# A change to a kernel

A Trainium2 kernel in Tile. Each change is traced through the code before it is run; then its result is given, and at the end why.

## The inputs

From the reference program:

~~~python
D_MODEL = 1024
BATCH = 1
SEQ = 512
DEPTH = 1
D_MIX = 2 * D_MODEL
N_GROUPS_MIX = 4
GROUP_W = D_MIX // N_GROUPS_MIX
HEAD_DIM = 64
Q_BLOCK = 128
EPS = 1e-6
NEG_INF = -1e30
TINY = 1e-30
FOX_HEADS = GROUP_W // HEAD_DIM
FOX_F_BIAS_INIT = 2.0
SSM_HEADS = GROUP_W // HEAD_DIM
SSM_STATE = 128
SSM_GROUPS = 2
SSM_CONV = 4
SSM_CHUNK = 128
SSM_CONV_DIM = GROUP_W + 2 * SSM_GROUPS * SSM_STATE
DT_MIN = 1e-3
DT_MAX = 1e-1
NSA_HEADS = GROUP_W // HEAD_DIM
NSA_KV_HEADS = 2
NSA_REP = NSA_HEADS // NSA_KV_HEADS
NSA_KV_W = NSA_KV_HEADS * HEAD_DIM
CMP_BLOCK = 32
CMP_STRIDE = 16
CMP_HIDDEN = 2 * HEAD_DIM
SEL_BLOCK = 64
SEL_TOPK = 16
WINDOW = 512
SEL_FORCE = 1e9
MEM_TOKENS = 256
MEM_HEADS = 4
MEM_HEAD_DIM = GROUP_W // MEM_HEADS
REL_BUCKETS = 32
REL_MAX_DIST = 128
FOX_COLS = 4 * GROUP_W + FOX_HEADS
SSM_COLS = GROUP_W + SSM_CONV_DIM + SSM_HEADS
NSA_COLS = 2 * GROUP_W + 6 * NSA_KV_W + 3 * NSA_HEADS
MEM_COLS = 2 * GROUP_W
_drawn_inputs = setup_inputs
def setup_inputs(seed: int = 0) -> dict:
    key = jax.random.key(seed)
    ks = jax.random.split(key, 20)
    f32 = jnp.float32
    def nrm(k, shape, scale):
        return scale * jax.random.normal(k, shape, f32)
    dt = jnp.exp(jax.random.uniform(ks[7], (DEPTH, SSM_HEADS), f32, math.log(DT_MIN), math.log(DT_MAX)))
    return {
        'x': nrm(ks[0], (BATCH, SEQ, D_MODEL), 1.0),
        'mem': nrm(ks[1], (BATCH, MEM_TOKENS, D_MODEL), 1.0),
        'norm_g': 1.0 + nrm(ks[2], (DEPTH, D_MODEL), 0.02),
        'w_in': nrm(ks[3], (DEPTH, D_MODEL, IN_COLS), D_MODEL ** -0.5),
        'fox_f_bias': FOX_F_BIAS_INIT + nrm(ks[4], (DEPTH, FOX_HEADS), 0.5),
        'ssm_conv_w': nrm(ks[5], (DEPTH, SSM_CONV, SSM_CONV_DIM), SSM_CONV ** -0.5),
        'ssm_conv_b': nrm(ks[6], (DEPTH, SSM_CONV_DIM), 0.02),
        'ssm_dt_bias': dt + jnp.log(-jnp.expm1(-dt)),
        'ssm_a_log': jnp.log(jax.random.uniform(ks[8], (DEPTH, SSM_HEADS), f32, 1.0, 16.0)),
        'ssm_d': 1.0 + nrm(ks[9], (DEPTH, SSM_HEADS), 0.1),
        'ssm_norm_g': 1.0 + nrm(ks[10], (DEPTH, GROUP_W), 0.02),
        'nsa_cmp_pe': nrm(ks[11], (DEPTH, 2, CMP_BLOCK, HEAD_DIM), 0.02),
        'nsa_cmp_w1': nrm(ks[12], (DEPTH, 2, CMP_BLOCK * HEAD_DIM, CMP_HIDDEN), (CMP_BLOCK * HEAD_DIM) ** -0.5),
        'nsa_cmp_w2': nrm(ks[13], (DEPTH, 2, CMP_HIDDEN, HEAD_DIM), CMP_HIDDEN ** -0.5),
        'rel_bias_table': nrm(ks[14], (REL_BUCKETS, NSA_HEADS), 0.5),
        'mem_norm_g': 1.0 + nrm(ks[15], (DEPTH, D_MODEL), 0.02),
        'w_mem_kv': nrm(ks[16], (DEPTH, D_MODEL, 2 * GROUP_W), D_MODEL ** -0.5),
        'w_out': nrm(ks[17], (DEPTH, D_MIX, D_MODEL), D_MIX ** -0.5),
        'final_norm_g': 1.0 + nrm(ks[18], (D_MODEL,), 0.02),
    }
def setup_inputs(seed=0):
    import zlib
    import numpy as np
    out = dict(_drawn_inputs(seed))
    spreads = {}
    factors = {'norm_g': 4.187,
     'ssm_conv_b': 30.344,
     'ssm_norm_g': 47.416,
     'nsa_cmp_pe': 37.022,
     'rel_bias_table': 3.498,
     'mem_norm_g': 8.0,
     'final_norm_g': 8.477,
     'ssm_d': 8.0}
    for name, (base, spread) in spreads.items():
        noise = np.random.default_rng([zlib.crc32(name.encode()), seed]).standard_normal(out[name].shape)
        drawn = base * np.exp(spread * noise) if base else spread * noise
        out[name] = __import__('jax').numpy.asarray(drawn.astype(out[name].dtype))
    for name, factor in factors.items():
        out[name] = (out[name] * factor).astype(out[name].dtype)
    return out
~~~

## The kernel

This version passes the check below. Parts that the changes do not touch are left out, as marked.

~~~python
import math
from contextlib import ExitStack
import numpy as np
import concourse.bass as bass
import concourse.tile as tile
from concourse import mybir
from concourse._compat import with_exitstack
FT = mybir.dt.float32
FR = mybir.dt.float32r
BF = mybir.dt.bfloat16
AF = mybir.ActivationFunctionType
OP = mybir.AluOpType
S, D, M = 512, 1024, 256
KT = D // 128
BIG = 1e30
EPS = 1e-6
BTW = 528
RVW = 656
# ... lines 19 to 24 stand in the diff
    + [("fq", 0), ("fk", 0), ("fq", 1), ("fk", 1), ("fg", 0), ("fq", 2), ("fk", 2), ("fg", 1),
       ("fq", 3), ("fk", 3), ("fg", 2), ("fg", 3)]
    + [("mk", 0), ("mq", 0), ("mk", 1), ("mq", 1), ("mk", 2), ("mg", 0), ("mk", 3)] + [("mv", i) for i in range(4)]
    + [("mq", 2), ("mg", 1), ("mq", 3), ("mg", 2), ("mg", 3)]
    + [("kc", 0), ("vc", 0), ("ks", 0), ("kw", 0), ("nq", 0)]
    + [("nq", 1), ("ng", 0), ("wo0", 0), ("wo0", 1), ("wo0", 2), ("wo0", 3), ("nq", 2),
       ("ng", 1), ("wo3", 0), ("wo3", 1), ("nq", 3), ("ng", 2)]
# ... lines 32 to 36 left out
class Sched:
    def __init__(self, ready):
# ... lines 39 to 41 left out
        self.clock = 0.0
        self.vec = 0.0
        self.spent = 0.0
    def add(self, key, gen):
        self.todo.append((key, gen))
    def fill(self, force=False):
        if not self.todo or not (force or self.ready(self.todo[0][0])):
            return False
        key, gen = self.todo[0]
        try:
            c = next(gen)
            self.clock += c
            self.spent += c
        except StopIteration:
            self.todo.pop(0)
            self.done.add(key)
        return True
    def need(self, key):
        while key not in self.done:
            self.fill(True)
    def wait(self, lat):
        t = self.clock + lat
# ... lines 64 to 69 stand in the diff
        return self.vec + lat
    def pipeline(self, steps, stages, depth, weight, quota):
        n = len(stages)
        at = [0] * n
        due = {}
        total = sum(weight(x) for x in steps)
        base, seen = self.spent, 0.0
        while at[-1] < len(steps):
            best = None
            for k in range(n - 1, -1, -1):
                i = at[k]
                if i >= len(steps) or (k and i >= at[k - 1]) or (k == 0 and i - at[-1] >= depth):
                    continue
                t = due.get((k, i), 0.0)
                if t <= self.clock:
                    best = (t, k, i)
                    break
                if best is None or t < best[0]:
                    best = (t, k, i)
            t, k, i = best
            if t > self.clock:
                if self.fill():
                    continue
                self.clock = t
            if k == 0:
                while self.spent - base < quota * seen / total and self.fill():
                    pass
                seen += weight(steps[i])
            r = stages[k](steps[i])
            due[k + 1, i] = self.ran(*r)
            at[k] += 1
@with_exitstack
def block_kernel(ctx, tc, I, out, dbg=None):
    nc = tc.nc
    V, A, P, T = nc.vector, nc.scalar, nc.gpsimd, nc.tensor
    NG = 50
    sb = ctx.enter_context(tc.tile_pool(name="sb", bufs=1))
    ps = ctx.enter_context(tc.tile_pool(name="ps", bufs=8, space=bass.MemoryType.PSUM))
    dr = ctx.enter_context(tc.tile_pool(name="dr", bufs=1, space=bass.MemoryType.DRAM))
    ctx.enter_context(tc.manual_schedule())
    def G(name, dt=FT, w=512, p=128):
        return sb.tile([p, w], dt, name=name, tag="g", bufs=NG)
    def B4(name, shape, dt=FT):
        return sb.tile(shape, dt, name=name, tag="b4", bufs=8)
    def C1(name, shape, dt=FT):
        return sb.tile(shape, dt, name=name)
    def SM(name, w):
        return sb.tile([128, w], FT, name=name, tag="sm", bufs=20)
    def MD(name, w):
        return sb.tile([128, w], FT, name=name, tag="md", bufs=6)
    def PS(name):
        return ps.tile([128, 512], FT, name=name, tag="ps", bufs=8)
    raw, wh, wl, state = {}, {}, {}, {"load": 0, "split": 0, "next": 0}
    def load(n):
# ... lines 124 to 130 stand in the diff
            i = state["split"]
# ... lines 132 to 139 stand in the diff
        i = state["next"]
        assert ORDER[i] == key, (ORDER[i], key)
        state["next"] += 1
        split(i + 3)
        load(i + 5)
        return wh.pop(i), wl.pop(i)
    vec = C1("vec", [128, 120])
    nc.sync.dma_start(out=vec, in_=I["vec"])
    xt = [G(f"xt{k}") for k in range(KT)]
    for k in range(KT):
        nc.sync.dma_start(out=xt[k], in_=I["xT"][:, k, :])
        if k in (0, 2, 5):
            load({0: 1, 2: 2, 5: 3}[k])
    xn = [B4("xn", [128, D]) for t in range(4)]
    for t in range(4):
        nc.sync.dma_start(out=xn[t], in_=I["xn"][t])
    cst = C1("cst", [128, 788])
    nc.sync.dma_start(out=cst, in_=I["cst"])
    ident, U, cmask, ind = cst[:, 0:128], cst[:, 128:256], cst[:, 256:768], cst[:, 768:776]
    m4, cgi = cst[0:64, 776:780], cst[0:64, 780:788]
    v_ng, v_mg = vec[:, 0:8], vec[:, 8:16]
    v_cw, v_cb = vec[:, 16:48], vec[:, 48:56]
    v_d, v_sg = vec[:, 56:60], vec[:, 60:64]
    v_pe = vec[:, 64:96]
    v_fd, v_al = vec[:, 96:112], vec[:, 112:120]
    ones = C1("ones", [128, 128])
    V.memset(ones, 1.0)
    nhalf = C1("nhalf", [128, 8])
    V.memset(nhalf, -0.5)
    def rsq(src, n, scale, name, r=None):
        v = SM(name + "v", n)
        V.tensor_scalar(out=v, in0=src, scalar1=scale, scalar2=EPS, op0=OP.mult, op1=OP.add)
        r = SM(name + "r", n) if r is None else r
        P.tensor_tensor(out=r, in0=v, in1=nhalf[:, :n], op=OP.pow)
# ... lines 174 to 184 left out
    pw = PS("pw")
    for i in range(WARM):
        T.matmul(pw, warm[:, :128], warm, start=True, stop=True)
    s4f = G("s4")
    P.memset(s4f, 0.0)
    fv = [G(f"fv{t}") for t in range(4)]
    nv = C1("nv", [128, 4, 296])
    uh, ul, hh, hl = [], [], [], []
    for k in range(KT):
        uh.append(G("uh", FR))
        A.activation(uh[k], xt[k], AF.Copy, scale=v_ng[:, k:k + 1])
# ... lines 196 to 203 stand in the diff
        for t in range(4):
            A.activation(xn[t], xn[t], AF.Square, accum_out=ss[:, t:t + 1])
        rsq(ss, 4, 1.0 / D, "rx", rx)
    def proj_b(name, n, per, width):
        pb = [PS("pb") for t in range(4)]
        for i in range(n):
            h_, l_ = get((name, i))
# ... lines 211 to 213 left out
            for x, w_ in (("h", h_), ("l", l_)):
                if name == "bv" and i == 2 and x == "l":
                    norm_x()
                for k in ks_:
                    cs = slice((k - i * per) * width, (k - i * per + 1) * width)
                    for t in range(4):
                        tk = slice(t * 128, (t + 1) * 128)
# ... lines 221 to 226 left out
    def norm_x():
        pr = PS("pr")
        bcast_rows(pr, rx, 4)
        for k in range(KT + 2):
            if k < KT:
                V.scalar_tensor_tensor(out=xt[k], in0=xt[k], scalar=v_ng[:, k:k + 1], in1=pr, op0=OP.mult, op1=OP.mult)
                hh.append(G("hh", FR))
                A.activation(hh[k], xt[k], AF.Copy)
            if k > 1:
                hl.append(G("hl", FR))
                (P if k % 2 else V).tensor_tensor(out=hl[k - 2], in0=xt[k - 2], in1=hh[k - 2].bitcast(FT), op=OP.subtract)
    def scaled(t, out_, in_):
        if t % 2:
            A.activation(out_, in_, AF.Copy, scale=rx[:, t:t + 1])
# ... lines 241 to 246 left out
    for i in range(4):
        nc.sync.dma_start(out=mt[i].rearrange("p (k m) -> p k m", k=2), in_=I["memT"][:, 2 * i:2 * i + 2, :])
    mn = [B4("mn", [128, D]) for _ in range(2)]
    for t in range(2):
        nc.sync.dma_start(out=mn[t], in_=I["mn"][t])
# ... lines 252 to 255 left out
    def ready(key):
        return not key[0].startswith("wo") or (int(key[0][2]), 3) in o_hl
    bg = Sched(ready)
    R = {}
    def tile_a(key, sink, h=None, width=512):
        h_, l_ = get(key)
        p = PS("pj")
        hi, lo = h if h else (hh, hl)
        for k in range(KT):
            cs = slice(k * 128, (k + 1) * 128)
            three(p[:, :width], (h_[:, cs], l_[:, cs]), (hi[k], lo[k]), k == 0, k == KT - 1, width)
            yield 3 * 0.43 * width
        sink(p[:, :width], key)
    def s_split(scale, width=512):
        def sink(p, key):
            if width == 512:
                hi, lo = G("qh", FR), G("ql", FR)
            else:
                t = G("qh", FR)
                hi, lo = t[:, :width], t[:, width:2 * width]
            if scale == 1.0:
                A.copy(out=hi, in_=p)
                V.tensor_tensor(out=lo, in0=p, in1=hi.bitcast(FT), op=OP.subtract)
            else:
                A.activation(hi, p, AF.Copy, scale=scale)
                V.scalar_tensor_tensor(out=lo, in0=p, scalar=scale, in1=hi.bitcast(FT), op0=OP.mult, op1=OP.subtract)
# ... lines 282 to 287 stand in the diff
            x, y = slice(64 * a, 64 * a + 64), slice(64 - 64 * a, 128 - 64 * a)
            A.activation(L[a][x], p[x], AF.Copy, scale=-0.125)
        for a in range(2):
            x, y = slice(64 * a, 64 * a + 64), slice(64 - 64 * a, 128 - 64 * a)
            V.scalar_tensor_tensor(out=L[a][y], in0=p[x], scalar=-0.125, in1=L[a][x].bitcast(FT),
                                   op0=OP.mult, op1=OP.subtract)
    def split_k(p, Rs, lo, cs, scale):
        for a in range(2):
            x, y = slice(64 * a, 64 * a + 64), slice(64 - 64 * a, 128 - 64 * a)
            A.activation(Rs[a][x, cs], p[x], AF.Copy, scale=scale)
        for a in range(2):
            x, y = slice(64 * a, 64 * a + 64), slice(64 - 64 * a, 128 - 64 * a)
            V.scalar_tensor_tensor(out=lo[x, cs], in0=p[x], scalar=scale, in1=Rs[a][x, cs].bitcast(FT),
# ... lines 301 to 306 stand in the diff
    def qk(p, L, Rs, lo, a, qs, cs):
        hs = slice(64 * a, 64 * a + 64)
        T.matmul(p, L[a][:, qs], Rs[a][:, cs], start=True, stop=False)
        T.matmul(p, L[a][hs, qs], lo[hs, cs], start=False, stop=True)
    def s_fq(p, key):
        s_q(p, key)
        M = [G("M", FR) for _ in range(2)]
        for a in range(2):
            x, y = slice(64 * a, 64 * a + 64), slice(64 - 64 * a, 128 - 64 * a)
            h = 2 * key[1] + a
            A.activation(M[a][x], p[x], AF.Copy, scale=-0.125)
# ... lines 318 to 323 stand in the diff
            A.activation(Rs[a][x], p[x], AF.Copy)
            V.tensor_copy(out=lo[a][y], in_=cr[y].bitcast(FT))
        for a in range(2):
            x, y = slice(64 * a, 64 * a + 64), slice(64 - 64 * a, 128 - 64 * a)
            V.tensor_copy(out=Rs[a][y], in_=p[x])
# ... lines 329 to 334 stand in the diff
        R[key] = g
    def put_o(mixer, j, o):
        hi, lo = G("oh", FR), G("ol", FR)
        A.copy(out=hi, in_=o)
        P.tensor_tensor(out=lo, in0=o, in1=hi.bitcast(FT), op=OP.subtract)
        o_hl[mixer, j] = (hi, lo)
    acc = []
    def load_acc():
        for t in range(4):
            acc.append(sb.tile([128, D], FT, name="acc", tag="b4", bufs=8))
            nc.sync.dma_start(out=acc[t], in_=I["xn"][t])
    fin = {}
    def finish(t, cc):
        if not fin:
            fin["g"] = B4("fgn", [128, D])
            nc.sync.dma_start(out=fin["g"], in_=I["fng"])
            for u in range(4):
                fin[u] = SM("fs", 4)
        cs = slice(cc * 256, (cc + 1) * 256)
        a = acc[t]
        sq = G("sq", FT, 256)
        A.activation(sq, a[:, cs], AF.Square, accum_out=fin[t][:, cc:cc + 1])
        if cc < 3:
            P.tensor_tensor(out=a[:, cs], in0=a[:, cs], in1=fin["g"][:, cs], op=OP.mult)
        else:
            s1 = SM("s1", 1)
            V.tensor_reduce(out=s1, in_=fin[t], axis=mybir.AxisListType.X, op=OP.add)
            r = rsq(s1, 1, 1.0 / D, "rf")
# ... lines 363 to 365 left out
            A.activation(a[:, 512:1024], a[:, 512:1024], AF.Copy, scale=r)
            nc.sync.dma_start(out=out[t][:, 512:1024], in_=a[:, 512:1024])
    def out_proj(mixer, cc):
        h_, l_ = get((f"wo{mixer}", cc))
        if not acc:
            load_acc()
        for t in range(4):
            p = PS("po")
            for f in range(4):
                hi, lo = o_hl[mixer, t if mixer == 1 else f]
                tk = slice(f * 128, (f + 1) * 128) if mixer == 1 else slice(t * 128, (t + 1) * 128)
                cs = slice(f * 256, (f + 1) * 256)
# ... lines 378 to 383 stand in the diff
    adders = {
        "fq": lambda k: tile_a(k, s_fq),
        "fk": lambda k: tile_a(k, s_fk),
        "fg": lambda k: tile_a(k, s_gate),
        "nq": lambda k: tile_a(k, s_q),
        "ng": lambda k: tile_a(k, s_gate),
        "z": lambda k: tile_a(k, s_gate),
        "mq": lambda k: tile_a(k, s_split(-(128 ** -0.5))),
        "mg": lambda k: tile_a(k, s_gate),
# ... lines 393 to 397 left out
    sp = C1("sp", [128, 4, 16])
    dA = C1("dA", [128, 32])
    gat = C1("gat", [128, 4, 24])
    def smalls():
        y = SM("y", 64).rearrange("p (t c) -> p t c", t=4)
        V.tensor_tensor(out=y, in0=nv[:, :, 256:272], in1=v_fd[:, None, :].to_broadcast([128, 4, 16]), op=OP.add)
        V.tensor_scalar(out=y[:, :, 0:8], in0=y[:, :, 0:8], scalar1=-1.0, scalar2=None, op0=OP.mult)
        e = SM("e", 64).rearrange("p (t c) -> p t c", t=4)
        V.scalar_tensor_tensor(out=e, in0=y, scalar=-1.0, in1=y, op0=OP.mult, op1=OP.max)
        A.activation(e, e, AF.Exp, scale=-1.0)
        z = SM("z", 64).rearrange("p (t c) -> p t c", t=4)
        V.tensor_scalar(out=z, in0=e, scalar1=2.0, scalar2=None, op0=OP.add)
        V.reciprocal(z, z)
        V.tensor_tensor(out=z, in0=z, in1=e, op=OP.mult)
        z2 = SM("z2", 64).rearrange("p (t c) -> p t c", t=4)
        V.tensor_tensor(out=z2, in0=z, in1=z, op=OP.mult)
        V.tensor_scalar(out=e, in0=z2, scalar1=1.0 / 17, scalar2=None, op0=OP.mult)
        for n in (15, 13, 11, 9, 7, 5, 3):
            V.scalar_tensor_tensor(out=e, in0=e, scalar=1.0 / n, in1=z2, op0=OP.add, op1=OP.mult)
        V.scalar_tensor_tensor(out=e, in0=e, scalar=1.0, in1=z, op0=OP.add, op1=OP.mult)
        V.tensor_scalar(out=y, in0=y, scalar1=0.0, scalar2=None, op0=OP.max)
        V.scalar_tensor_tensor(out=sp, in0=e, scalar=2.0, in1=y, op0=OP.mult, op1=OP.add)
# ... lines 420 to 423 left out
        V.scalar_tensor_tensor(out=dA.rearrange("p (t h) -> p t h", t=4), in0=sp[:, :, 8:16], scalar=-1.0,
                               in1=ea[:, None, :].to_broadcast([128, 4, 8]), op0=OP.mult, op1=OP.mult)
        A.activation(gat, nv[:, :, 272:296], AF.Tanh, scale=0.5)
        V.tensor_scalar(out=gat, in0=gat, scalar1=1.0, scalar2=0.5, op0=OP.add, op1=OP.mult)
    def fox_bias():
        s4 = s4f.rearrange("p (t c) -> p t c", t=4)
        p = PS("pd")
        for t in range(4):
            for u in range(t + 1):
                T.matmul(p[:, t * 128:(t + 1) * 128], s4[:, u, :], U if u == t else ones, start=u == 0, stop=u == t)
        cr = G("cr", FR)
        A.activation(cr, p, AF.Copy, scale=-1.0)
        for r in (slice(32, 64), slice(96, 128)):
            V.scalar_tensor_tensor(out=cr[r], in0=p[r], scalar=-1.0, in1=cr[r].bitcast(FT),
                                   op0=OP.mult, op1=OP.subtract)
        return cr
    def softmax_neg(p, w, mask, nm, sm_, name):
        t = G(name, FT, w) if w > 64 else SM(name, w)
        V.tensor_tensor_reduce(out=t, in0=p, in1=mask, scale=1.0, scalar=BIG / 10, op0=OP.add, op1=OP.min, accum_out=nm)
        A.activation(t, t, AF.Exp, scale=-1.0, bias=nm, accum_out=sm_)
# ... lines 444 to 451 left out
    def transposes(blocks, pts):
        i = 0
        while i < len(blocks):
            n = min(4, len(blocks) - i)
            p = PS("pT")
            for k in range(n):
                T.transpose(p[:, k * 128:(k + 1) * 128], blocks[i + k], ident)
            pt = G("pt", FT, n * 128)
# ... lines 460 to 463 left out
    def fox():
        st = {}
        def s1(s):
            j, b = s
            if b == 0:
                bg.need(("fk", j))
            if b >= 2 and j < 3:
                bg.need((("fq", "fk")[b - 2], j + 1))
            L, Ms = R["fq", j]
            Rs, lo = R["fk", j]
            w = (b + 1) * 128
            qs = slice(b * 128, (b + 1) * 128)
            nm, sm_ = SM("nm", 2), SM("sm", 2)
            pr = []
            for a in range(2):
                p = PS("pS")
                T.matmul(p[:, :w], L[a][:, qs], Rs[a][:, :w], start=True, stop=False)
                T.matmul(p[:, :w], Ms[a][:, qs], lo[a][:, :w], start=False, stop=True)
                pr.append(softmax_neg(p[:, :w], w, cmask[:, 512 - w:], nm[:, a:a + 1], sm_[:, a:a + 1], "pF"))
            rs = SM("rs", 2)
            V.reciprocal(rs, sm_)
# ... lines 485 to 498 stand in the diff
            if b == 0:
                st["o"] = PS("pO")
            o = st["o"]
            for k in range(b + 1):
                for a in range(2):
                    T.matmul(o[64 * a:64 * a + 64, b * 128:(b + 1) * 128],
# ... lines 505 to 511 stand in the diff
            if b == 3:
                bg.need(("fg", j))
                of = G("of")
                V.scalar_tensor_tensor(out=of, in0=o, scalar=0.5, in1=R.pop(("fg", j)), op0=OP.mult, op1=OP.mult)
# ... lines 516 to 522 stand in the diff
    oneh = B4("oneh", [33, RVW])
    nc.sync.dma_start(out=oneh, in_=I["onehot"])
    tb = C1("tb", [33, 8])
    nc.sync.dma_start(out=tb[0:32], in_=I["rel"])
    V.memset(tb[32:33], -BIG)
    w2 = C1("w2", [128, 2, 64])
    nc.sync.dma_start(out=w2, in_=I["w2"])
    w1 = []
    def load_w1():
        for j in range(2):
            w1.append([B4("w1", [128, 8, 128]) for _ in range(2)])
            for h in range(2):
                nc.sync.dma_start(out=w1[j][h], in_=I["w1"][j, :, h * 8:(h + 1) * 8, :])
    def rel_bias():
        sbv = G("rvs", FT, 512), G("rvt", FT, 512)
        for i in range(2):
            p = PS("prv")
            cs = slice(i * 328, (i + 1) * 328)
            T.matmul(p[:8, :328], tb, oneh[:, cs], start=True, stop=True)
            A.activation(sbv[i][:8, :328], p[:8, :328], AF.Copy, scale=-1.0)
# ... lines 543 to 546 left out
                nc.sync.dma_start(out=rows[j][a], in_=bass.AP(tensor=src.tensor, offset=src.offset,
                                                              ap=[[0, 128], [1, RVW]]))
            yield 0
    def bias_tile(j):
        t = B4("bt", [128, 2, BTW])
        for a in range(2):
            src = rows[j][a]
# ... lines 554 to 564 stand in the diff
        x = B4("xst", [128, 2, 512])
        V.tensor_copy(out=x[0:64, 0, :], in_=t[0:64])
        V.tensor_copy(out=x[64:128, 1, 0:511], in_=t[64:128, 1:512])
        nc.sync.dma_start(out=x[64:128, 0, 0:511], in_=t[0:64, 1:512])
        nc.sync.dma_start(out=x[0:64, 1, :], in_=t[64:128, :])
        xst[key[0]] = x
    def compress():
# ... lines 572 to 578 stand in the diff
            x = xst.pop(nm)
            xp.append(B4("xp", [128, 16, 64]))
            P.memset(xp[j][:, :, 62:64], 0.0)
            for c2 in range(2):
                for g in range(2):
                    P.tensor_tensor(
                        out=xp[j][:, c2 * 8:(c2 + 1) * 8, g * 31:(g + 1) * 31],
# ... lines 586 to 588 left out
        bg.wait(7000)
        p = PS("pcm")
# ... lines 591 to 596 left out
        V.scalar_tensor_tensor(out=th, in0=th, scalar=1.0, in1=p[:, :128], op0=OP.add, op1=OP.mult)
        bg.clock += 4400
        bg.wait(2500)
        p = PS("pct")
        T.transpose(p[:, :128], th, ident)
        tt = MD("tt", 128)
        V.tensor_copy(out=tt, in_=p[:, :128])
        bg.wait(2000)
        ps_ = [tt[:, 0:62], tt[:, 64:126]]
# ... lines 606 to 612 stand in the diff
        A.activation(vcm[0:31], q[:31, :128], AF.Copy, scale=0.5)
    def nsa():
        st, bts = {}, {}
        def s1(s):
            j, b, a = s
            if b == 0 and a == 0:
                bg.need(("nq", j))
                if j == 0:
                    bg.need(("kw", 0))
                    bg.need(("nq", 0))
                    bts[0] = bias_tile(0)
                if j < 3:
                    bts[j + 1] = bias_tile(j + 1)
            if b == 2 and j < 3:
                bg.need(("nq", j + 1))
            bt = bts[j]
            L = R["nq", j]
            Rw, low = R["kw", 0]
            w = (b + 1) * 128
# ... lines 632 to 649 stand in the diff
            tw = softmax_neg(p2[:, :w], w, bt[:, a, 512 - w:512], nm[:, 2:3], sm_[:, 2:3], "pN")
            V.tensor_scalar(out=rs, in0=sm_, scalar1=1e-30, scalar2=None, op0=OP.max)
            V.reciprocal(rs, rs)
            gc = a * 4 + j
            V.tensor_tensor(out=rs, in0=rs, in1=gat[:, b, gc:gc + 17:8], op=OP.mult)
            pcp = SM("pcp", 32)
            V.memset(pcp, 0.0) if nc_ < 32 else None
            V.tensor_scalar(out=pcp[:, :nc_], in0=tc_, scalar1=rs[:, 0:1], scalar2=None, op0=OP.mult)
# ... lines 658 to 664 stand in the diff
            pts = []
            blocks = [t[:, k * 128:(k + 1) * 128] for t in (ts, tw) for k in range(b + 1)]
            transposes(blocks, pts)
            p = PS("pT")
            T.transpose(p[:32, :128], pcp, ident)
# ... lines 670 to 676 stand in the diff
                return 0, 0, 0
            if b == 0:
                st["o"] = PS("pO")
            o = st["o"]
            pa = [st.pop((j, b, x)) for x in range(2)]
            os_ = [o[64 * x:64 * x + 64, b * 128:(b + 1) * 128] for x in range(2)]
            for x in range(2):
                T.matmul(os_[x], vcm[:, x * 64:(x + 1) * 64], pa[x][1][:32], start=True, stop=False)
            for br in range(2):
                for k in range(b + 1):
                    for x in range(2):
# ... lines 688 to 694 stand in the diff
                return 0, 0, 0
            o = st.pop(("e", s))
            if b == 3:
                bg.need(("ng", j))
                of = G("of")
                V.scalar_tensor_tensor(out=of, in0=o, scalar=0.5, in1=R.pop(("ng", j)), op0=OP.mult, op1=OP.mult)
# ... lines 701 to 710 stand in the diff
        V.memset(cb[:, 0:3], 0.0)
        A.copy(out=cb[:, 3:515], in_=p)
        A.activation(y, p, AF.Identity, scale=cwh[:, i * 4 + 3:i * 4 + 4], bias=cbh[:, i:i + 1])
        for k in range(3):
            V.scalar_tensor_tensor(out=y, in0=cb[:, k:k + 512], scalar=cwh[:, i * 4 + k:i * 4 + k + 1], in1=y,
                                   op0=OP.mult, op1=OP.add)
        th = G("th")
        A.activation(th, y, AF.Tanh)
        V.scalar_tensor_tensor(out=y, in0=th, scalar=1.0, in1=y, op0=OP.add, op1=OP.mult)
        xs[i] = y
    cwh = C1("cwh", [128, 32])
    V.tensor_scalar(out=cwh, in0=v_cw, scalar1=0.5, scalar2=None, op0=OP.mult)
    cbh = C1("cbh", [128, 8])
    V.tensor_scalar(out=cbh, in0=v_cb, scalar1=0.5, scalar2=None, op0=OP.mult)
    umask = C1("umask", [128, 128])
    V.tensor_scalar(out=umask, in0=U, scalar1=BIG, scalar2=-BIG, op0=OP.mult, op1=OP.add)
    def ssm_pre():
        pa = PS("pa")
        T.matmul(pa[:, 0:32], U, dA, start=True, stop=True)
        T.matmul(pa[:, 32:64], ones, dA, start=True, stop=True)
        nacs, dte, decR = (C1(n, [128, 32]) for n in ("nacs", "dte", "decR"))
        V.tensor_scalar(out=nacs, in0=pa[:, 0:32], scalar1=-1.0, scalar2=None, op0=OP.mult)
        V.tensor_tensor(out=dte, in0=pa[:, 32:64], in1=nacs, op=OP.add)
# ... lines 734 to 736 left out
        V.tensor_copy(out=dA2[:, 0:32], in_=dA)
        V.tensor_copy(out=dA2[:, 32:64], in_=dA)
        bg.wait(1000)
        pa = PS("pa")
        T.matmul(pa[:64, :128], dA2, U, start=True, stop=True)
        ar = sb.tile([64, 128], FR, name="ar", tag="md", bufs=6)
        A.copy(out=ar, in_=pa[:64, :128])
        V.tensor_tensor(out=ar[32:64], in0=pa[32:64, :128], in1=ar[32:64].bitcast(FT), op=OP.subtract)
        bd = G("bd", FR)
        V.tensor_tensor(out=bd[:64].rearrange("p (i l) -> p i l", i=4),
                        in0=ar.bitcast(FT)[:, None, :].to_broadcast([64, 4, 128]),
                        in1=m4[:, :, None].to_broadcast([64, 4, 128]), op=OP.mult)
        cgs = B4("cgs", [64, 8, 128], FR)
        V.tensor_copy(out=cgs, in_=cgi[:, :, None].to_broadcast([64, 8, 128]))
        return nacs, dte, decR, bd, cgs
    def ssm():
        bg.need(("z", 3))
# ... lines 754 to 756 left out
        V.tensor_copy(out=dtv.rearrange("p (t h) -> p t h", t=4), in_=sp[:, :, 8:16])
        prev = None
        st = {}
        def s1(c):
            ck = slice(c * 128, (c + 1) * 128)
            prs = []
            for g in range(2):
                pr = PS("pR")
                T.matmul(pr, cgs[:, c * 2 + g, :], bd[:64], start=True, stop=True)
                prs.append(pr)
            pg = PS("pG")
            for g in range(2):
                T.matmul(pg[:, g * 128:(g + 1) * 128], xs[4 + g][:, ck], xs[6 + g][:, ck], start=True, stop=True)
            pt = PS("pX")
            for j in range(4):
                T.transpose(pt[:, j * 128:(j + 1) * 128], xs[j][:, ck], ident)
            if c < 3:
                pb_ = PS("pB")
# ... lines 775 to 791 left out
            if c < 3:
                bt = G("bt", FT, 256)
                A.copy(out=bt, in_=pb_[:, :256])
                xde = G("xde")
                P.tensor_tensor(out=xde.rearrange("p (h d) -> p h d", h=8),
                                in0=xdt.rearrange("p (h d) -> p h d", h=8), in1=hb(dte, c), op=OP.mult)
            for g in range(2):
                m = mt[g]
                for i in range(4):
                    h = c * 8 + g * 4 + i
                    A.activation(m[:, i * 128:(i + 1) * 128], m[:, i * 128:(i + 1) * 128], AF.Exp, bias=nacs[:, h:h + 1])
                mv = m.rearrange("p (h l) -> p h l", h=4)
                V.tensor_tensor(out=mv, in0=mv, in1=pg[:, None, g * 128:(g + 1) * 128].to_broadcast([128, 4, 128]),
                                op=OP.mult)
                if c:
# ... lines 807 to 813 stand in the diff
            old = prev
            if c < 3:
                pst = PS("pst")
                for g in range(2):
                    T.matmul(pst[:, g * 256:(g + 1) * 256], bt[:, g * 128:(g + 1) * 128], xde[:, g * 256:(g + 1) * 256],
                             start=True, stop=True)
                new = G("prev")
                if c == 0:
                    V.tensor_copy(out=new, in_=pst)
                else:
                    nvw = new.rearrange("p (h d) -> p h d", h=8)
                    V.tensor_tensor(out=nvw, in0=prev.rearrange("p (h d) -> p h d", h=8), in1=hb(decR, c), op=OP.mult)
# ... lines 826 to 832 stand in the diff
            po = PS("pY")
            for j in range(4):
                for a in range(2):
                    h = 2 * j + a
                    T.matmul(po[64 * a:64 * a + 64, j * 128:(j + 1) * 128], xdt[:, h * 64:(h + 1) * 64],
                             mt[j // 2][:, (h % 4) * 128:(h % 4 + 1) * 128], start=True, stop=c == 0)
                if c:
# ... lines 840 to 845 left out
            for j in range(4):
                jc = slice(j * 128, (j + 1) * 128)
                V.scalar_tensor_tensor(out=yc[:, jc], in0=xs[j][:, ck], scalar=v_d[:, j:j + 1], in1=po[:, jc],
                                       op0=OP.mult, op1=OP.add)
            for j in range(4):
                jc = slice(j * 128, (j + 1) * 128)
                V.scalar_tensor_tensor(out=yc[:, jc], in0=yc[:, jc], scalar=0.5, in1=R["z", j][:, ck],
                                       op0=OP.mult, op1=OP.mult)
            A.activation(sq, yc, AF.Square)
            for g in range(2):
                P.tensor_tensor(out=sq[:, g * 256:g * 256 + 128], in0=sq[:, g * 256:g * 256 + 128],
                                in1=sq[:, g * 256 + 128:g * 256 + 256], op=OP.add)
# ... lines 858 to 871 stand in the diff
            bcast_rows(pr, r, 2)
            of, hi, lo = G("of"), G("oh", FR), G("ol", FR)
            V.tensor_tensor(out=of.rearrange("p (g j l) -> p g j l", g=2, j=2),
                            in0=yc.rearrange("p (g j l) -> p g j l", g=2, j=2),
                            in1=pr[:, :256].rearrange("p (g l) -> p g l", g=2)[:, :, None, :].to_broadcast([128, 2, 2, 128]),
                            op=OP.mult)
            A.copy(out=hi, in_=of)
# ... lines 879 to 885 stand in the diff
    mh, ml = [], []
    def mem_r():
        ms = SM("ms", 2)
        for t in range(2):
            A.activation(mn[t], mn[t], AF.Square, accum_out=ms[:, t:t + 1])
        return rsq(ms, 2, 1.0 / D, "rm")
    def prep_mem(r):
        pr = PS("prm")
        bcast_rows(pr, r, 2)
        for i in range(4):
            hi, lo = G("mh", FR), G("ml", FR)
            for k in range(2):
                cs = slice(k * 256, (k + 1) * 256)
# ... lines 899 to 901 left out
            P.tensor_tensor(out=lo, in0=mt[i], in1=hi.bitcast(FT), op=OP.subtract)
            for k in range(2):
                mh.append(hi[:, k * 256:(k + 1) * 256])
                ml.append(lo[:, k * 256:(k + 1) * 256])
            yield 0
    def mem_v():
        p = [PS("pmv") for _ in range(2)]
        mvt = [G("mv") for _ in range(2)]
        for i in range(4):
            h_, l_ = get(("mv", i))
            for k2 in range(2):
                k = 2 * i + k2
                cs = slice(k2 * 512, (k2 + 1) * 512)
                for t in range(2):
                    tk = slice(t * 128, (t + 1) * 128)
# ... lines 917 to 920 left out
        R["mv"] = mvt
    def mem():
        st = {}
        def s1(s):
            j, b2 = s
            bg.need(("mq", min(j + b2, 3)))
            qh, ql = R["mq", j]
            kh, kl = R["mk", j]
            p = PS("pS")
            for i in range(2):
                qs = slice((2 * b2 + i) * 128, (2 * b2 + i + 1) * 128)
                three(p[:, i * 256:(i + 1) * 256], (qh[:, qs], ql[:, qs]), (kh, kl), True, True, 0)
            nm, sm_, rs = SM("nm", 2), SM("sm", 2), SM("rs", 2)
            V.tensor_reduce(out=nm, in_=p.rearrange("p (i m) -> p i m", i=2), axis=mybir.AxisListType.X, op=OP.min)
            t = G("pM")
            for i in range(2):
                cs = slice(i * 256, (i + 1) * 256)
                A.activation(t[:, cs], p[:, cs], AF.Exp, scale=-1.0, bias=nm[:, i:i + 1], accum_out=sm_[:, i:i + 1])
            V.reciprocal(rs, sm_)
            for i in range(2):
# ... lines 941 to 947 stand in the diff
            for k in range(2):
                for i in range(2):
                    T.transpose(p[:, (k * 2 + i) * 128:(k * 2 + i + 1) * 128],
                                t[:, i * 256 + k * 128:i * 256 + (k + 1) * 128], ident)
# ... lines 952 to 958 stand in the diff
            if b2 == 0:
                st["o"] = PS("pO")
            o = st["o"]
            for k in range(2):
# ... lines 963 to 969 stand in the diff
            if b2 == 1:
                bg.need(("mg", j))
                of = G("of")
                V.scalar_tensor_tensor(out=of, in0=o, scalar=0.5, in1=R.pop(("mg", j)), op0=OP.mult, op1=OP.mult)
# ... lines 974 to 985 stand in the diff
    adders.update(extra)
    seen_mv = False
    for key in ORDER[7:]:
        if key[0] == "mv":
            if not seen_mv:
                bg.add(("mv", 0), mem_v())
                seen_mv = True
            continue
        if key == ("fg", 2):
            bg.add(("memx", 0), prep_mem(rm))
        if key == ("fg", 2):
            bg.add(("rel", 0), rel_bias())
        bg.add(key, adders[key[0]](key))
    bg.need(("fq", 0))
    bg.wait(1500)
    cr = fox_bias()
    bg.need(("fk", 0))
    bg.wait(5000)
# ... lines 1004 to 1008 left out
    bg.need(("nq", 1))
    nsa()
    ssm()
    while bg.todo:
        bg.fill(True)
# ... lines 1014 to 1018 left out
def _layout(a):
# ... lines 1020 to 1036 left out
    wst = np.zeros((len(ORDER), 128, 1024), w.dtype)
    for i, (k, j) in enumerate(ORDER):
        if k == "bv":
            wst[i] = bv[2 * j:2 * j + 2].transpose(1, 0, 2).reshape(128, 1024)
        elif k == "bc":
            wst[i, :, :888] = bc[3 * j:3 * j + 3].transpose(1, 0, 2).reshape(128, 888)
        elif k == "mv":
            wst[i] = mv[2 * j:2 * j + 2].transpose(1, 0, 2).reshape(128, 1024)
        elif k == "mk":
            wst[i] = ta(wm, r(0, j))
        elif k[:2] == "wo":
            m = wo[rows[int(k[2])]].reshape(4, 128, 1024)[:, :, 256 * j:256 * (j + 1)]
            wst[i] = m.transpose(1, 0, 2).reshape(128, 1024)
        else:
            cols = {"fq": lambda: r(FOX, j), "fk": lambda: r(FOX + 512, j), "fg": lambda: r(FOX + 1536, j),
# ... lines 1052 to 1055 left out
                    "ks": lambda: r(NSA + 768, 0), "kw": lambda: r(NSA + 1024, 0),
                    "mq": lambda: r(MEM, j), "mg": lambda: r(MEM + 512, j)}[k]()
            wst[i] = ta(w, cols)
# ... lines 1059 to 1063 left out
    vec = np.concatenate([
# ... lines 1065 to 1082 left out
    return {
        "wst": wst,
# ... lines 1085 to 1088 left out
        "cst": cst, "vec": c(vec), "onehot": oneh, "rel": c(f["rel_bias_table"]),
# ... lines 1090 to 1093 left out
def build(nc, arrays, dbg=None):
    I = {n: nc.dram_tensor("in_" + n, v.shape, mybir.dt.from_np(v.dtype), kind="ExternalInput").ap()
         for n, v in arrays.items()}
    out = nc.dram_tensor("out_0", (4, 128, 1024), FT, kind="ExternalOutput").ap()
    with tile.TileContext(nc) as tc:
        block_kernel(tc, I, out, dbg)
# ... lines 1100 to 1107 left out
~~~

## The check

Each version is built for the chip and then run in the instruction-level simulator with its race detector on. The run must end, and the outputs must be finite and agree with the reference within bounds. A version can fail by a data race, a semaphore race, a deadlock, NaN or inf, wrong values, a read of memory that it has not written, or a refusal by the build. The simulator fills memory that was never written with NaN and refuses most reads of bytes that still belong to an earlier tile. Tile gives a tile its slot at its first write; tiles of one tag take their slots in the order in which the code first writes them, while other ready work may be reordered; a deadlock over slots is found when the kernel is built.

## Change 1, to the kernel above

~~~diff
--- before.py
+++ after.py
@@ -19,6 +19,12 @@
 LAST = 1
 WARM = 14
 QF, QM, QN, QS = 70e3, 50e3, 130e3, 8e3
+DF, DM, DN, DS = 5, 4, 5, 3
+F1, F2, F3 = 2000, 1500, 600
+N1, N2, N3 = 2500, 2000, 600
+M1, M2, M3 = 3000, 1500, 600
+S1, S2, S3, S4 = 2500, 1500, 2500, 2000
+VQ, VK, VG, VC, VO = 1300, 3000, 700, 2600, 350
 FOX, SSM, NSA, MEM = 0, 2056, 3600, 5416
 ORDER = (
     [("bv", i) for i in range(4)] + [("bc", i) for i in range(3)]
@@ -64,6 +70,8 @@
         while self.clock < t:
             if not self.fill():
                 self.clock = t
+    def load(self, cost):
+        self.vec = max(self.vec, self.clock) + cost
     def ran(self, pe, vec, lat):
         self.clock += pe
         self.vec = max(self.vec, self.clock) + vec
@@ -124,7 +132,11 @@
         while state["load"] < min(n, len(ORDER)):
             i = state["load"]
             raw[i] = sb.tile([128, 1024], FT, name="raw", bufs=3)
-            nc.sync.dma_start(out=raw[i], in_=I["wst"][i])
+            if i == 0:
+                for h in range(2):
+                    nc.sync.dma_start(out=raw[i][:, h * 512:(h + 1) * 512], in_=I["wst"][i, :, h * 512:(h + 1) * 512])
+            else:
+                nc.sync.dma_start(out=raw[i], in_=I["wst"][i])
             state["load"] += 1
     def split(n):
         while state["split"] < min(n, len(ORDER)):
@@ -132,8 +144,9 @@
             load(i + 1)
             wh[i] = sb.tile([128, 1024], FR, name="wh", bufs=4)
             wl[i] = sb.tile([128, 1024], FR, name="wl", bufs=4)
-            A.activation(wh[i], raw[i], AF.Copy)
-            P.tensor_tensor(out=wl[i], in0=raw[i], in1=wh[i].bitcast(FT), op=OP.subtract)
+            for h in ((slice(0, 512), slice(512, 1024)) if i == 0 else (slice(0, 1024),)):
+                A.activation(wh[i][:, h], raw[i][:, h], AF.Copy)
+                P.tensor_tensor(out=wl[i][:, h], in0=raw[i][:, h], in1=wh[i].bitcast(FT)[:, h], op=OP.subtract)
             del raw[i]
             state["split"] += 1
     def get(key):
@@ -196,8 +209,8 @@
         ul.append(G("ul", FR))
         V.scalar_tensor_tensor(out=ul[k], in0=xt[k], scalar=v_ng[:, k:k + 1], in1=uh[k].bitcast(FT),
                                op0=OP.mult, op1=OP.subtract)
-        if k % 2:
-            split(min(k // 2 + 1, 2))
+        if k in (0, 3):
+            split(1 if k == 0 else 2)
     rx = C1("rx", [128, 4])
     def stat_x():
         ss = SM("ss", 4)
@@ -282,6 +295,7 @@
             R[key] = (hi, lo)
         return sink
     def s_q(p, key):
+        bg.load(VQ)
         L = [G("L", FR) for _ in range(2)]
         R[key] = L
         for a in range(2):
@@ -301,6 +315,7 @@
                                    op0=OP.mult, op1=OP.subtract)
             V.tensor_scalar(out=Rs[a][y, cs], in0=p[x], scalar1=scale, scalar2=None, op0=OP.mult)
     def s_k(p, key):
+        bg.load(VK)
         Rs, lo = [G("Rk", FR) for _ in range(2)], G("Rl", FR)
         split_k(p, Rs, lo, slice(0, 512), 1.0)
         R[key] = (Rs, lo)
@@ -318,6 +333,7 @@
             A.activation(M[a][y], ind[y, h:h + 1].to_broadcast([64, 512]), AF.Copy)
         R[key] = (R[key], M)
     def s_fk(p, key):
+        bg.load(VK)
         Rs, lo = [G("Rk", FR) for _ in range(2)], [G("Rl", FR) for _ in range(2)]
         for a in range(2):
             x, y = slice(64 * a, 64 * a + 64), slice(64 - 64 * a, 128 - 64 * a)
@@ -329,6 +345,7 @@
             V.tensor_tensor(out=lo[a][x], in0=p[x], in1=Rs[a][x].bitcast(FT), op=OP.subtract)
         R[key] = (Rs, lo)
     def s_gate(p, key):
+        bg.load(VG)
         g = G("sg")
         A.activation(g, p, AF.Tanh, scale=0.5)
         V.scalar_tensor_tensor(out=g, in0=g, scalar=1.0, in1=p, op0=OP.add, op1=OP.mult)
@@ -378,6 +395,7 @@
                 three(p[:, :256], (hi[:, tk], lo[:, tk]), (h_[:, cs], l_[:, cs]), f == 0, f == 3, 256)
                 yield 3 * 107
             a = acc[t][:, cc * 256:(cc + 1) * 256]
+            bg.load(VO)
             V.tensor_tensor(out=a, in0=a, in1=p[:, :256], op=OP.add)
             if mixer == LAST:
                 finish(t, cc)
@@ -485,14 +503,14 @@
             for a in range(2):
                 V.tensor_scalar(out=pr[a], in0=pr[a], scalar1=rs[:, a:a + 1], scalar2=None, op0=OP.mult)
             st[s] = pr
-            return 4 * max(107, 0.42 * w), 4.0 * w + 250, 1.4 * w + 2000
+            return 4 * max(107, 0.42 * w), 4.0 * w + 250, 1.4 * w + F1
         def s2(s):
             j, b = s
             pr = st[s]
             pts = []
             transposes([pr[a][:, k * 128:(k + 1) * 128] for a in range(2) for k in range(b + 1)], pts)
             st[s] = pts
-            return 218 * (b + 1), 300 * (b + 1), 1500
+            return 218 * (b + 1), 300 * (b + 1), F2
         def s3(s):
             j, b = s
             pts = st.pop(s)
@@ -505,7 +523,7 @@
                              fv[k][:, (2 * j + a) * 64:(2 * j + a + 1) * 64], pts[a * (b + 1) + k],
                              start=k == 0, stop=k == b)
             st["e", s] = o
-            return 274 * (b + 1), 0, 600
+            return 274 * (b + 1), 0, F3
         def s4(s):
             j, b = s
             o = st.pop(("e", s))
@@ -516,7 +534,7 @@
                 put_o(0, j, of)
                 del R["fq", j], R["fk", j]
             return 0, 0, 0
-        bg.pipeline([(j, b) for j in range(4) for b in range(4)], [s1, s2, s3, s4], 5,
+        bg.pipeline([(j, b) for j in range(4) for b in range(4)], [s1, s2, s3, s4], DF,
                     lambda s: s[1] + 2, QF)
     rv = dr.tile([8, RVW], FT, name="rv")
     rows = [[dr.tile([128, RVW], FT, name=f"rows{j}_{a}") for a in range(2)] for j in range(4)]
@@ -554,11 +572,17 @@
             nc.sync.dma_start(out=t[:, a, :], in_=bass.AP(tensor=src.tensor, offset=src.offset + 127,
                                                           ap=[[RVW - 1, 128], [1, BTW]]))
         return t
-    kcx = [C1("kx0", [128, 544], FR), C1("kx1", [128, 544], FR)], C1("kxl", [128, 544], FR)
+    kcx = [C1("kx0", [128, 672], FR), C1("kx1", [128, 672], FR)], C1("kxl", [128, 672], FR)
     vcm = C1("vcm", [32, 128])
     def s_ks(p, key):
-        split_k(p, kcx[0], kcx[1], slice(32, 544), 1.0)
+        bg.load(VK)
+        split_k(p, kcx[0], kcx[1], slice(160, 672), 1.0)
     xst = {}
+    def s_kw(p, key):
+        s_k(p, key)
+        Rs, lo = R[key]
+        for d, x in zip((kcx[0][0], kcx[0][1], kcx[1]), (Rs[0], Rs[1], lo)):
+            V.tensor_copy(out=d[:, 0:128], in_=x[:, 0:128].bitcast(FT))
     def s_kv(p, key):
         t = G("kv")
         A.copy(out=t, in_=p)
@@ -572,7 +596,7 @@
         bg.need(("kc", 0))
         bg.need(("vc", 0))
         for x in (kcx[0][0], kcx[0][1], kcx[1]):
-            V.memset(x[:, 0:32].bitcast(FT), 0.0)
+            V.memset(x[:, 128:160].bitcast(FT), 0.0)
         V.memset(vcm, 0.0)
         xp = []
         for j, nm in ((0, "kc"), (1, "vc")):
@@ -606,7 +630,7 @@
         q = PS("pcq")
         for g in range(2):
             T.matmul(q[64 * g:64 * g + 64, :31], w2[:, 0, :], ps_[0][:, g * 31:(g + 1) * 31], start=True, stop=True)
-        split_k(q[:, :31], kcx[0], kcx[1], slice(0, 31), 0.5)
+        split_k(q[:, :31], kcx[0], kcx[1], slice(128, 159), 0.5)
         q = PS("pcq")
         for g in range(2):
             T.matmul(q[:31, g * 64:(g + 1) * 64], ps_[1][:, g * 31:(g + 1) * 31], w2[:, 1, :], start=True, stop=True)
@@ -632,18 +656,22 @@
             nc_ = 8 * (b + 1)
             qs = slice(b * 128, (b + 1) * 128)
             nm, sm_, rs = SM("nm", 3), SM("sm", 3), SM("rs", 3)
-            if b < 3:
+            if b == 0:
                 p = PS("pS")
-                qk(p[:, :32 + w], L, kcx[0], kcx[1], a, qs, slice(0, 32 + w))
-                pc, p1 = p[:, :nc_], p[:, 32:32 + w]
+                qk(p[:, :288], L, kcx[0], kcx[1], a, qs, slice(0, 288))
+                p2, pc, p1 = p[:, :128], p[:, 128:128 + nc_], p[:, 160:288]
             else:
-                p = PS("pC")
-                qk(p[:, :32], L, kcx[0], kcx[1], a, qs, slice(0, 32))
-                p1 = PS("pS")
-                qk(p1, L, kcx[0], kcx[1], a, qs, slice(32, 544))
-                pc = p[:, :nc_]
-            p2 = PS("pW")
-            qk(p2[:, :w], L, Rw, low, a, qs, slice(0, w))
+                p = PS("pS")
+                if b < 3:
+                    qk(p[:, :32 + w], L, kcx[0], kcx[1], a, qs, slice(128, 160 + w))
+                    pc, p1 = p[:, :nc_], p[:, 32:32 + w]
+                else:
+                    qk(p[:, :32], L, kcx[0], kcx[1], a, qs, slice(128, 160))
+                    p1 = PS("pS")
+                    qk(p1, L, kcx[0], kcx[1], a, qs, slice(160, 672))
+                    pc = p[:, :nc_]
+                p2 = PS("pW")
+                qk(p2[:, :w], L, Rw, low, a, qs, slice(0, w))
             cb = 415 - 128 * b
             tc_ = softmax_neg(pc, nc_, bt[:, a, cb:cb + 16 * (nc_ - 1) + 1:16], nm[:, 0:1], sm_[:, 0:1], "pN")
             ts = softmax_neg(p1, w, bt[:, a, 512 - w:512], nm[:, 1:2], sm_[:, 1:2], "pN")
@@ -658,7 +686,7 @@
             V.tensor_scalar(out=ts, in0=ts, scalar1=rs[:, 1:2], scalar2=None, op0=OP.mult)
             V.tensor_scalar(out=tw, in0=tw, scalar1=rs[:, 2:3], scalar2=None, op0=OP.mult)
             st[s] = (pcp, ts, tw)
-            return 4 * max(107, 0.42 * w) + (214 if b == 3 else 30), 4.0 * w + 700, 1.4 * w + 2500
+            return 4 * max(107 if b else 60, 0.42 * w) + (214 if b == 3 else 30), 4.0 * w + 700, 1.4 * w + N1
         def s2(s):
             j, b, a = s
             pcp, ts, tw = st[s]
@@ -670,7 +698,7 @@
             ct = MD("ct", 128)
             evac(ct[:32], p[:32, :128])
             st[s] = (pts, ct)
-            return 218 * (b + 1) + 109, 300 * (b + 1), 2000
+            return 218 * (b + 1) + 109, 300 * (b + 1), N2
         def s3(s):
             j, b, a = s
             if a == 0:
@@ -688,7 +716,7 @@
                         T.matmul(os_[x], nv[:, k, br * 128 + x * 64:br * 128 + x * 64 + 64], pa[x][0][br * (b + 1) + k],
                                  start=False, stop=br == 1 and k == b)
             st["e", s] = o
-            return 548 * (b + 1) + 274, 0, 600
+            return 548 * (b + 1) + 274, 0, N3
         def s4(s):
             j, b, a = s
             if a == 0:
@@ -701,10 +729,11 @@
                 put_o(2, j, of)
                 del R["nq", j]
             return 0, 0, 0
-        bg.pipeline([(j, b, a) for j in range(4) for b in range(4) for a in range(2)], [s1, s2, s3, s4], 5,
+        bg.pipeline([(j, b, a) for j in range(4) for b in range(4) for a in range(2)], [s1, s2, s3, s4], DN,
                     lambda s: s[1] + 2, QN)
     xs = {}
     def s_conv(p, key):
+        bg.load(VC)
         i = key[1]
         cb = sb.tile([128, 516], FT, name="cb", bufs=2)
         y = G("xs")
@@ -807,7 +836,7 @@
                     ev = ce[g].rearrange("p (h l) -> p h l", h=4)
                     P.tensor_tensor(out=ev, in0=ev, in1=xs[6 + g][:, None, ck].to_broadcast([128, 4, 128]), op=OP.mult)
             st[c] = (xdt, mt, ce, bt, xde)
-            return 1800, 3200, 2500
+            return 1800, 3200, S1
         def s2(c):
             nonlocal prev
             xdt, mt, ce, bt, xde = st[c]
@@ -826,7 +855,7 @@
                     V.tensor_tensor(out=new, in0=new, in1=pst, op=OP.add)
                 prev = new
             st[c] = (xdt, mt, ce, old)
-            return 860, 1200, 1500
+            return 860, 1200, S2
         def s3(c):
             ck = slice(c * 128, (c + 1) * 128)
             xdt, mt, ce, old = st.pop(c)
@@ -858,14 +887,14 @@
             P.tensor_tensor(out=yc.rearrange("p (j l) -> p j l", j=4), in0=yc.rearrange("p (j l) -> p j l", j=4),
                             in1=v_sg[:, :, None].to_broadcast([128, 4, 128]), op=OP.mult)
             st[c] = (yc, sq)
-            return 2200, 2200, 2500
+            return 2200, 2200, S3
         def s4(c):
             yc, sq = st[c]
             pn = PS("pn")
             for g in range(2):
                 T.matmul(pn[:, g:g + 1], sq[:, g * 256:g * 256 + 128], ones[:, 0:1], start=True, stop=True)
             st[c] = (yc, rsq(pn[:, 0:2], 2, 1.0 / 256, "rs"))
-            return 430, 70, 2000
+            return 430, 70, S4
         def s5(c):
             yc, r = st.pop(c)
             pr = PS("prs")
@@ -879,7 +908,7 @@
             P.tensor_tensor(out=lo, in0=of, in1=hi.bitcast(FT), op=OP.subtract)
             o_hl[1, c] = (hi, lo)
             return 440, 600, 0
-        bg.pipeline(list(range(4)), [s1, s2, s3, s4, s5], 3, lambda s: 1, QS)
+        bg.pipeline(list(range(4)), [s1, s2, s3, s4, s5], DS, lambda s: 1, QS)
         for j in range(4):
             del R["z", j]
         xs.clear()
@@ -941,7 +970,7 @@
                 cs = slice(i * 256, (i + 1) * 256)
                 V.tensor_scalar(out=t[:, cs], in0=t[:, cs], scalar1=rs[:, i:i + 1], scalar2=None, op0=OP.mult)
             st[s] = t
-            return 660, 1400, 3000
+            return 660, 1400, M1
         def s2(s):
             t = st[s]
             p = PS("pT")
@@ -952,7 +981,7 @@
             pt = G("pt")
             evac(pt, p)
             st[s] = pt
-            return 440, 300, 1500
+            return 440, 300, M2
         def s3(s):
             j, b2 = s
             pt = st.pop(s)
@@ -963,7 +992,7 @@
                 T.matmul(o[:, b2 * 256:(b2 + 1) * 256], R["mv"][k][:, j * 128:(j + 1) * 128],
                          pt[:, k * 256:(k + 1) * 256], start=k == 0, stop=k == 1)
             st["e", s] = o
-            return 860, 0, 600
+            return 860, 0, M3
         def s4(s):
             j, b2 = s
             o = st.pop(("e", s))
@@ -974,12 +1003,12 @@
                 put_o(3, j, of)
                 del R["mq", j], R["mk", j]
             return 0, 0, 0
-        bg.pipeline([(j, b) for j in range(4) for b in range(2)], [s1, s2, s3, s4], 4, lambda s: 1, QM)
+        bg.pipeline([(j, b) for j in range(4) for b in range(2)], [s1, s2, s3, s4], DM, lambda s: 1, QM)
     smalls()
     rm = mem_r()
     extra = {
         "kc": lambda k: tile_a(k, s_kv), "vc": lambda k: tile_a(k, s_kv),
-        "ks": lambda k: tile_a(k, s_ks), "kw": lambda k: tile_a(k, s_k),
+        "ks": lambda k: tile_a(k, s_ks), "kw": lambda k: tile_a(k, s_kw),
         "xb": lambda k: tile_a(k, s_conv),
         "mk": lambda k: tile_a(k, s_split(1.0, 256), (mh, ml), 256),
     }
~~~

### Trace

1. The hunks, in order.
- Constants: DF, DM, DN, DS and F/N/M/S repeat the old literals. VQ, VK, VG, VC, VO are new.
- `Sched.load` raises `vec`, so only the Python-side emission order can change.
- Raw block 0 arrives in two DMAs and is split in two halves (tags raw, wh, wl).
- Early `split` calls move from odd k to k = 0 and 3.
- `bg.load` is added to s_q, s_k, s_fk, s_gate, s_ks, s_conv and out_proj.
- kx0, kx1 and kxl grow from 544 to 672 columns. The ks columns move to 160:672 and the compressed keys to 128:159, with the memset on 128:160.
- New `s_kw` copies the first 128 window keys into columns 0:128.
- nsa s1 at b == 0 issues one 288-column score group; later b keep two or three groups. The tag "pC" name becomes "pS", still PSUM tag ps.
- `extra` maps kw to s_kw.

2. Block 0. Halves 0:512 and 512:1024 cover all 1024 columns of raw[0], wh[0] and wl[0]. Each half is written by its DMA before the activation and the subtract read the same half. `wh[i].bitcast(FT)[:, h]` reads what the activation wrote, and Tile adds the waits. This closes.

3. Early splits. At k=0, split(1) handles i=0 and calls load(1), already reached by load(1) in the xt loop. At k=3, split(2) handles i=1. The old code called split(1) at k=1 and split(2) at k=3, 5 and 7. get(0) then calls split(3), needing raw[2], which load(3) issued. At most 3 raw buffers are live. This closes.

4. Who writes kcx columns 0:128? s_k allocates Rs[0], Rs[1] and lo. split_k writes Rs[a][x], Rs[a][y] and lo[x] for both a, so all 128 partitions and 512 columns exist. R[key] holds (Rs, lo) before s_kw unpacks it. The copies run on VectorE, SBUF to SBUF, full partitions, fp32 read and FR write, with values already rounded. The bytes are initialised.

5. Does b == 0 line up? `slice(0, 288)` yields window keys in p[:, 0:128], compressed keys in 128:160 and selected keys 0..127 in 160:288. `pc = p[:, 128:136]` and `p1 = p[:, 160:288]` match. 288 fp32 is 1152 bytes, inside one 2 KiB bank. qk has start=True on its first matmul and start=False on the second over the same columns, so one group covers them. p2 needs w=128, which holds at b=0.

6. Middle trip b=1: w=256, slice 128:416, 288 columns, pc at 0:16 and p1 at 32:288. At b=2: 128:544, 416 columns. Last b=3: 128:160 into one bank and 160:672, 512 columns, into another. All end at or before 672, and column 159 stays zero from the memset.

7. Is column range 0:128 ready in time? s1 runs `bg.need(("kw", 0))` before its first qk at j=0, and ks precedes kw in ORDER with todo popped from the front. compress fills 128:160; its call site is left out, but it already had to precede nsa for the old columns 0:32. Tile orders these engine accesses. This closes.

8. PSUM. softmax_neg takes one PSUM input p plus the SBUF mask, legal for VectorE. At b == 0 one bank is used instead of two, which lessens the pressure.

9. Emission order. `bg.load` delays `due`, so more fills may precede a stage. get still pops ORDER in sequence because todo keeps that order. Whether 50 g slots still suffice cannot be run fully by hand; slot order could in principle be upset. No cycle is shown.

10. SBUF space. The kcx tiles are separate C1 tiles: 128 columns × 4 B × 3 = 1536 B more per partition. Is there room? Per partition from printed lines:
- g: 50 × 2048 = 102400.
- b4: the largest is bt, 2 × 528 × 4 = 4224, times 8 = 33792.
- sm: 20 × 256 = 5120. md: 6 × 512 = 3072.
- raw, wh, wl: 11 × 4096 = 45056.
- cb: 2 × 2064 = 4128.
Subtotal 193568.

11. The C1 tiles: vec 480, cst 3152, ones 512, nhalf 32, nv 4736, rx 16, sp 256, dA 128, gat 384, tb 32, w2 512, vcm 512, cwh 128, cbh 32, umask 512, and nacs, dte, decR 384. That is 11808. kcx is 3 × 2688 = 8064, where it was 6528. After the change the sum is 193568 + 11808 + 8064 = 213440 B, before any padding or any tile in omitted lines.

12. The Trainium skill's SBUF page gives 224 KiB active less 16 KiB descriptor scratch, about 208 KiB usable, which is 212992 B. The earlier version's printed tiles make 211904 B, under that by 1088 B, less than one more g slot. The new version is over by at least 448 B. Every tile comes from one pool held open through the kernel, each C1 name with its own slot, and no tag shrank. The only softness is the "about" in the limit, since the scratch setting is not printed.

13. Weighing. Indexing, initialisation and PSUM layout hold, the riskiest new read (columns 0:288) being closed by `bg.need(("kw", 0))` and the s_kw copies. The space sum is met first, at build, on every schedule. A slot cycle from shifted emission order is only possible. The forecast is that the build refuses the kernel for lack of SBUF, with a pass left open if the real limit is a little higher.

Verdict before the run: the build refuses it (chance of passing: 42 in 100).

### Result

The version was refused by the build.

~~~text
ValueError: Not enough space for pool "sb" with 208.5 kb per partition, max_allocated=0 in MemoryType.SB. There was 207.8740234375 kb per partition left
  Pool allocated at kernel.py:114
  line 1134, in kernel: build(nc, arrays)
  line 1128, in build: block_kernel(tc, I, out, dbg)
~~~

## Trying a fix

Steps 10 to 12 found it: the message's 208.5 kb is 213504 B, their 213440 B plus padding, against 207.8740234375 kb, or 212863 B. A repair must free 641 B; halving "cb" frees 2080 B, and its uses all end inside s_conv.

~~~diff
--- before.py
+++ after.py
@@ -736,5 +736,5 @@
         bg.load(VC)
         i = key[1]
-        cb = sb.tile([128, 516], FT, name="cb", bufs=2)
+        cb = sb.tile([128, 516], FT, name="cb", bufs=1)
         y = G("xs")
         V.memset(cb[:, 0:3], 0.0)
~~~

The pool falls to 211424 B, 1439 B under the room left. Each `cb` is last read by the tap loop before the next s_conv writes its own, so one slot makes a wait on earlier instructions only and no cycle. The wider kcx tiles stay. The open risk is a fault the refusal hid: a cycle over the 50 g slots or the sm slots from the emission order that `bg.load` shifts. Chance of passing: 79 in 100.

The patched version passed the check.

The run confirms that the narrower pool builds and that one `cb` slot passes the check with the emission order that `bg.load` shifts; the patched version was not run on a chip. The patch cures the fault and keeps every hunk. The next s_conv's `memset` and `A.copy` into `cb` must wait for the previous tap loop's last read.

## Why change 1 failed

The deciding rule is that the slots of an SBUF pool, each rounded up to 32 B per partition, must together fit what is left of the partition; the code gives the slots, and the build tests the sum before anything runs.

Before the change the three kcx tiles stood at 544 columns. The pool then needed 211968 B with padding, and 895 B to spare protected these lines.

On a chip. The build refuses this version, so no program exists and nothing reaches a chip.

The trace in hindsight. Steps 10 to 12 decided it. The subtotals 193568, 11808 and 8064 recount correctly.

Step 12 has one false phrase. "Every tile comes from one pool" is wrong: the code opens sb, ps and dr, although only sb is in SBUF. The padding that step 11 set aside is worth 64 B: 16 for cst, 16 for rx and 16 for each of two cb slots.

Its 212992 B was the skill page's approximate 208 KiB; the build had 129 B less, so the real excess is 641 B, within its "at least 448 B". Step 7 rested on a left-out call site of compress. Step 9's slot-order doubt could not show on the refused version; the patched version passed with the same 50 g slots.

To carry over. When a change adds slots to an SBUF pool, or widens the largest tile of a tag there, add up every tag's largest tile times its bufs, each slot rounded up to 32 B, and compare with what is left of the partition, which can be a little under 208 KiB even for the only SBUF pool.
